# A change to a kernel

A Trainium2 kernel in raw Bass. Each change is traced through the code before it is run; then its result is given, and at the end why.

## The inputs

From the reference program:

~~~python
D_MODEL = 1024
BATCH = 1
SEQ = 256
DEPTH = 1
N_MEM = 256
DA_HEADS = 4
DA_HEAD_DIM = 64
DA_V_DIM = 2 * DA_HEAD_DIM
DA_WIDTH = DA_HEADS * 2 * DA_HEAD_DIM
ROPE_THETA = 10000.0
Q_BLOCK = 128
SSM_WIDTH = 512
SSM_GROUP = 16
SSM_GROUPS = SSM_WIDTH // SSM_GROUP
SSM_STATE = 64
X_HEADS = 4
X_HEAD_DIM = D_MODEL // X_HEADS
N_EXPERTS = 32
TOP_K = 4
D_FF = D_MODEL
SWIGLU_LIMIT = 7.0
SWIGLU_ALPHA = 1.702
MOE_BLOCK = 256
EPS = 1e-6
IN_WIDTH = 3 * DA_WIDTH + SSM_WIDTH + 2 * D_MODEL
IN_SPLITS = (DA_WIDTH, 2 * DA_WIDTH, 3 * DA_WIDTH, 3 * DA_WIDTH + SSM_WIDTH, 3 * DA_WIDTH + SSM_WIDTH + D_MODEL)
kernel_name = 'hybrid_diffattn_s5_moe_encoder_layer'
~~~

The reference program's inputs, by name, type and shape:

~~~text
x: float32 [1, 256, 1024]
mem: float32 [1, 256, 1024]
norm_mix_g: float32 [1, 1024]
w_in: float32 [1, 1024, 4096]
lambda_q1: float32 [1, 64]
lambda_k1: float32 [1, 64]
lambda_q2: float32 [1, 64]
lambda_k2: float32 [1, 64]
subln_g: float32 [1, 128]
ssm_a_re: float32 [1, 2, 32, 64]
ssm_a_im: float32 [1, 2, 32, 64]
ssm_log_dt: float32 [1, 2, 32]
ssm_b_re: float32 [1, 2, 32, 64, 16]
ssm_b_im: float32 [1, 2, 32, 64, 16]
ssm_c_re: float32 [1, 2, 32, 16, 64]
ssm_c_im: float32 [1, 2, 32, 16, 64]
ssm_d: float32 [1, 512]
w_glu: float32 [1, 512, 1024]
w_branch_attn: float32 [1, 512, 1024]
w_branch_ssm: float32 [1, 512, 1024]
w_mix_out: float32 [1, 1024, 1024]
norm_cross_g: float32 [1, 1024]
norm_mem_g: float32 [1, 1024]
w_xq: float32 [1, 1024, 1024]
w_xkv: float32 [1, 1024, 2048]
w_xo: float32 [1, 1024, 1024]
norm_ffn_g: float32 [1, 1024]
w_router: float32 [1, 1024, 32]
b_router: float32 [1, 32]
w_e1: float32 [1, 32, 1024, 2048]
b_e1: float32 [1, 32, 2048]
w_e2: float32 [1, 32, 1024, 1024]
b_e2: float32 [1, 32, 1024]
norm_final_g: float32 [1024]
~~~

## The kernel

This version passes the check below. Parts that the changes do not touch are left out, as marked.

~~~python
from contextlib import ExitStack
import concourse.bass as bass
from concourse import mybir
F32 = mybir.dt.float32
I32 = mybir.dt.int32
ALU = mybir.AluOpType
ACT = mybir.ActivationFunctionType
AX = mybir.AxisListType
P = 128
D = 1024
L = 256
KD = D // P
NT = L // P
HEADS = 4
DH = 64
WA = 512
G, NS, HG = 32, 64, 16
TC = 8
NC = L // TC
NE, TOPK = 32, 4
SLOTS = 64
EXTRA = (L * TOPK - 1) // SLOTS
# ... lines 23 to 33 left out
C_ONE = C_UP + P
C_BLK = C_ONE + P
C_M16 = C_BLK + P
# ... lines 37 to 40 left out
C_END = C_TRI + NE
# ... lines 42 to 58 left out
def build(nc, T, out):
    ctx = ExitStack()
    with ctx:
        def sb(name, cols, parts=P, dt=F32):
            return ctx.enter_context(nc.sbuf_tensor(name, [parts, cols], dt))
        def sem(name):
            return ctx.enter_context(nc.semaphore(name))
        ring = sb("ring", 8 * 2048 + 8 * 1024)
# ... lines 67 to 74 left out
        bbar = ring[:, 22528:23552].rearrange("p (c g h) -> p c g h", c=2, g=G)
        tmp_v = ring[:, 23552:24064].rearrange("p (g h) -> p g h", g=G)
# ... lines 77 to 86 left out
        con = sb("con", C_END)
# ... lines 88 to 90 left out
        h3 = hres[:, :].rearrange("p (t n) -> p t n", t=NT)
        hnt = sb("hnt", KD * L)
        hnT = hnt[:, :].rearrange("p (k l) -> p k l", k=KD)
        a1 = sb("a1", 2048)
# ... lines 95 to 110 left out
        on = t1[:, 1024:2048].rearrange("p (t h e) -> p t h e", t=NT, h=HEADS)
        memT = t3[:, :].rearrange("p (k l) -> p k l", k=KD)
        mkT = t2[:, :].rearrange("p (k l) -> p k l", k=KD)
        mn = hnt[:, :].rearrange("p (t n) -> p t n", t=NT)
        mvn = t1[:, :].rearrange("p (t n) -> p t n", t=NT)
        big = sb("big", 1024 + 4 * HG)
        kT1 = big[:, 0:1024].rearrange("p (h l) -> p h l", h=HEADS)
        tap0 = big[:, 1024:].rearrange("p (j h) -> p j h", j=4)
# ... lines 119 to 122 left out
        ct = ct_[:, :].rearrange("p (c j n) -> p c j n", c=2, j=4)
# ... lines 124 to 129 left out
        graw = ring[0:4 * KD, 16384:16384 + P]
        gains = sb("gains", 4 * KD)
        st = sb("st", 64)
        lamb = sb("lamb", 4 * DH)
        lam8 = sb("lam8", 2 * 2 * 2 * G)
        sm = sb("sm", 3 * NT * 4 + 8)
        idx = sb("idx", NE + EXTRA + 2, dt=I32)
# ... lines 137 to 143 stand in the diff
        s_out = sem("out_written"); s_dskip = sem("d_loaded")
        s_slot = [sem(f"slot{i}_loaded") for i in range(STAGE)]
        s_used = sem("slots_used")
        s_v = sem("dve_step"); s_a = sem("act_step"); s_p = sem("pool_step")
        names = """root tile0 epsv ssq u4r usb dtl mag red trig tabsrc tabp taba bspl vev utp uta ctp cta scp smx pex pwv wtp wta pvp on
            otp ota lamx laml bp s5wd kp kta k0p kse kz ltp lta ltv zp zka zkv ztp zva zvv scan enta entv mka mva
            sgm bav yp ygel ytp graw yta gls osv bsv mh xqa xsp xmx xex xpn xtp xta xop xoa xh lgp lgv lex msk
            rkp rkv gdv gdp gda cup cuv ovp ovi hn3 gfin accd rope gates qkp qka sumsq normed tokp
            tokv""".split()
        S = {n: sem(n) for n in names}
        s_w1 = [sem(f"w1_chunk{k}_loaded") for k in range(KD)]
        s_w2 = [sem(f"w2_pair{k}_loaded") for k in range(KD // 2)]
        m_sel = sem("block_selected"); m_selw = sem("block_weighted"); m_x = sem("block_gathered")
        m_xn = sem("block_tokens_copied"); m_xt = sem("block_tokens_turned"); m_xT = sem("block_tokens_ready")
        m_w1u = sem("w1_chunks_consumed"); m_w2u = sem("w2_pairs_consumed"); m_st = sem("scatter_transposed")
        m_gs = sem("scatter_ready"); m_g2 = sem("gate_clamped"); m_sig = sem("gate_sigmoid"); m_act = sem("hidden_ready")
        m_at = sem("hidden_turned"); m_hT = sem("hidden_turned_ready"); m_y = sem("y_ready"); m_v = sem("block_dve_step")
        m_sc = sem("scattered")
        cols = {"u": ("w_in", 3 * WA), "q": ("w_in", 0), "k": ("w_in", WA), "v": ("w_in", 2 * WA)}
        SLABS = [(n, *cols[n], D) for n in "uqkv"]
        for n, w, c0, rows, count in (("ga", "w_in", 4 * WA, D, 2), ("gs", "w_in", 6 * WA, D, 2), ("mk", "w_xkv", 0, D, 2),
                                      ("mv", "w_xkv", D, D, 2), ("ba", "w_branch_attn", 0, WA, 2), ("gl", "w_glu", 0, WA, 2),
                                      ("bs", "w_branch_ssm", 0, WA, 2), ("mx", "w_mix_out", 0, D, 2),
                                      ("xq", "w_xq", 0, D, 2), ("xo", "w_xo", 0, D, 2)):
# ... lines 168 to 172 left out
        def slab_done(eng, name):
            eng.wait_ge(s_used, SLAB_END[name])
        w1_dram = T["w_e1"].rearrange("a e (k p) n -> (a e) k p n", p=P)
        w2_dram = T["w_e2"].rearrange("a e (k p) n -> (a e) p k n", p=P)
# ... lines 177 to 205 left out
        offs = part(6400, NE + EXTRA + 1)
# ... lines 207 to 209 left out
        ovf = part(6552, 2 * EXTRA + 1)
# ... lines 211 to 213 left out
        blk = part(7176, 2 * EXTRA + 1)[0:NE]
        p2 = a1[:, :].rearrange("p (h t l) -> p h t l", h=HEADS, t=NT)
# ... lines 216 to 218 left out
        gfin = t1[:, 0:D]
        be1 = t3
        gffn = wi_[:, :]
        be2 = t2[:, 0:D]
# ... lines 223 to 229 stand in the diff
            for i, (slab, w, r, c) in enumerate(SLOT_USES):
                if i >= STAGE:
                    sp.wait_ge(s_used, i - STAGE + 1)
                src = T[w][0, r:r + WA, c:c + WA].rearrange("(k p) n -> p k n", p=P)
                sp.dma_start(slot[i % STAGE], src).then_inc(s_slot[i % STAGE], 16)
                if i + 1 == SLAB_END["xq1"]:
                    sp.wait_ge(S["ytp"], 1)
                    for k in range(KD):
                        load_w1(sp, None, k)
                    for k in range(KD // 2):
                        load_w2(sp, None, k)
            def refill(it, e):
                for k in range(KD):
                    sp.wait_ge(m_w1u, KD * (it - 1) + k + 1)
                    load_w1(sp, e, k)
                for kk in range(KD // 2):
                    sp.wait_ge(m_w2u, (KD // 2) * (it - 1) + kk + 1)
                    load_w2(sp, e, kk)
            with sp.Fori(1, NE) as e:
# ... lines 249 to 260 stand in the diff
            def link(ins):
                steps[0] += 1
                ins.then_inc(s_p, 1)
                pool.wait_ge(s_p, steps[0])
# ... lines 265 to 267 left out
            pool.dma_start(are, T["ssm_a_re"].rearrange("a d g p -> g (a d) p")).then_inc(s_small, 16)
            pool.dma_start(aim, T["ssm_a_im"].rearrange("a d g p -> g (a d) p")).then_inc(s_small, 16)
            pool.dma_start(ldt, T["ssm_log_dt"].rearrange("a d g -> g (a d)"),
                           allow_slow_non_contiguous=True).then_inc(s_small, 16)
            pool.wait_ge(S["graw"], 1)
            for c, n in enumerate(("ssm_c_re", "ssm_c_im")):
                for d in range(2):
                    dst = craw[:, c, :, d * NS:(d + 1) * NS]
                    src = T[n][0, d].rearrange("(j a) h p -> (a h) j p", j=4)
                    pool.dma_start(dst, src).then_inc(s_craw, 16)
            for c, n in enumerate(("ssm_b_re", "ssm_b_im")):
                for d in range(2):
                    pool.dma_start(braw[d * NS:(d + 1) * NS, c], T[n][0, d].rearrange("g p h -> p g h")).then_inc(s_braw, 16)
            for i, n in enumerate(("lambda_q1", "lambda_k1", "lambda_q2", "lambda_k2")):
                pool.dma_start(lamb[:, i * DH:(i + 1) * DH], T[n].broadcast_to([P, DH])).then_inc(s_lamb, 16)
            pool.dma_start(st[:, 32:33], T["subln_g"].rearrange("a p -> p a"), allow_slow_non_contiguous=True).then_inc(s_dskip, 16)
            pool.dma_start(st[:, 36:40], T["ssm_d"].rearrange("a (j p) -> p (a j)", p=P),
# ... lines 285 to 287 left out
            cr = ct[:, 0].rearrange("p j (a h) -> p (j a) h", h=HG)
            cn = ct[:, 1].rearrange("p j (a h) -> p (j a) h", h=HG)
            for t in range(TC):
                lr = wpow[:, 0, t, :].unsqueeze(2).to_broadcast([P, G, HG])
                li = wpow[:, 1, t, :].unsqueeze(2).to_broadcast([P, G, HG])
# ... lines 293 to 302 left out
            pool.dma_start(mn, T["mem"].rearrange("a (t p) n -> p (a t) n", p=P)).then_inc(s_mem, 16)
            pool.wait_ge(S["kse"], 1)
            pool.dma_start(taps_dram[:, :, 128:144].rearrange("(j a) h n -> (a h) j n", j=4), tap0).then_inc(s_tap0, 16)
            pool.wait_ge(s_tap0, 16)
            pool.wait_ge(s_tapw, 8 * 16)
            for t in range(TC):
                pool.dma_start(toep[HG * t:HG * (t + 1)],
                               taps_dram[:, :, HG * (TC - t):HG * (TC - t) + P].rearrange("g h n -> h g n")).then_inc(s_toep, 16)
            slab_done(pool, "bs1")
            pool.dma_start(gffn, T["norm_ffn_g"].broadcast_to([P, D])).then_inc(s_gf, 16)
            pool.dma_start(wr, T["w_router"].rearrange("a (k p) e -> p (a k) e", p=P)).then_inc(s_rt, 16)
            pool.wait_ge(S["xop"], 2)
            pool.dma_start(brt, T["b_router"].broadcast_to([P, NE])).then_inc(s_rt, 16)
            pool.memset(t2[:, 0:D], 0.0)
            link(pool.memset(t3[:, :], 0.0))
            pool.dma_start(t3[0:NE, :], T["b_e1"].rearrange("a e n -> (a e) n")).then_inc(s_b1, 16)
            pool.dma_start(t2[0:NE, 0:D], T["b_e2"].rearrange("a e n -> (a e) n")).then_inc(s_b1, 16)
            pool.dma_start(gfin, T["norm_final_g"].rearrange("(a n) -> a n", a=1).broadcast_to([P, D])).then_inc(s_gf, 16)
# ... lines 321 to 325 left out
        def _(pe):
            readers = [[], [], [], []]
            slots_used = [0]
            def take(u, *who):
                for name, n in readers[u]:
                    pe.wait_ge(S[name], n)
                readers[u] = list(who)
# ... lines 333 to 363 left out
            def turn_some(src, i, u, norm):
                pe.wait_ge(S["normed"], NT * (norm + 1))
# ... lines 366 to 371 left out
            def turn_tile(src, t, u, norm):
                pe.wait_ge(S["normed"], NT * norm + t + 1)
# ... lines 374 to 403 left out
            pe.wait_ge(s_con, 16)
            pe.wait_ge(s_gain, 64)
# ... lines 406 to 429 left out
            take(PC, ("uta", 1))
# ... lines 431 to 434 left out
            for n, src, u in ((1, qn, PD), (2, kn, PC)):
                pe.wait_ge(S["rope"], n)
                take(u, ("qka", n))
# ... lines 438 to 441 left out
            def scores(h):
                take(PD, ("smx", h + 1), ("pex", 4 * (h + 1)))
# ... lines 444 to 449 left out
            def turn_probs(h):
                pe.wait_ge(S["pwv"], h + 1)
                take(PC, ("wta", h + 1))
# ... lines 453 to 456 left out
            def values(h):
                pe.wait_ge(S["wta"], h + 1)
                if h == 0:
                    take(PA, ("on", 1))
                for t in range(NT):
                    for k in range(NT):
# ... lines 463 to 468 stand in the diff
            flipped("ga1", PB, hnT, ("gates", 2))
            turn_probs(0)
            scores(1)
# ... lines 472 to 480 left out
            pe.wait_ge(S["bspl"], 1)
            take(PB, ("kta", 1))
            for a in range(8):
                for c in range(2):
                    for j in range(4):
# ... lines 486 to 497 stand in the diff
            for r in range(8):
                u, read = ((PB, "lta"), (PD, "ltv"))[r % 2]
                take(u, (read, r // 2 + 1))
# ... lines 501 to 506 left out
            for i, (u, read) in enumerate(((PB, "zka"), (PD, "zkv"))):
                take(u, (read, 1))
# ... lines 509 to 513 left out
            turn_some(mn, 0, PC, 1)
            for i, (u, read) in enumerate(((PB, "zka"), (PD, "zkv"))):
                pe.wait_ge(S[read], 1)
                take(u, ("zva", 2 * i + 2), ("zvv", 2 * i + 2))
# ... lines 518 to 523 left out
            turn_some(mn, 1, PA, 1)
            pe.wait_ge(S["tokv"], 4)
            flipped("mk0", PC, memT, ("mka", 1))
            flipped("mk1", PD, memT, ("mka", 2))
            pe.wait_ge(S["on"], 2)
            take(PA, ("ota", 1))
            for h in range(HEADS):
# ... lines 531 to 537 stand in the diff
            pe.wait_ge(S["entv"], 1)
            take(PD, ("ygel", 1))
            for a in range(8):
                for i in range(3):
# ... lines 542 to 546 left out
            last.then_inc(S["yp"], 1)
            natural("mv1", PC, memT, ("mva", 2))
            pe.wait_ge(S["ygel"], 1)
            take(PA, ("yta", 1))
# ... lines 551 to 556 stand in the diff
            flipped("gl1", PD, yT, ("gls", 1))
            flipped("ba1", PA, oT, ("bav", 2))
            pe.wait_ge(S["osv"], 1)
            flipped("bs0", PB, osT, ("bsv", 2))
# ... lines 561 to 567 left out
            take(PC, ("xqa", 1))
            take(PD, ("xqa", 2))
# ... lines 570 to 576 left out
            for i, u in enumerate((PA, PB)):
                pe.wait_ge(S["xqa"], i + 1)
                take(u, ("xmx", i + 1), ("xex", 4 * (i + 1)))
# ... lines 580 to 586 left out
            for i, u in enumerate((PC, PD)):
                pe.wait_ge(S["xpn"], i + 1)
                take(u, ("xta", i + 1))
# ... lines 590 to 595 left out
            pe.wait_ge(S["mva"], 2)
# ... lines 597 to 611 left out
            def route(t):
                pe.wait_ge(S["tokv"], 7 + t)
                take(PB, ("lgv", t + 1))
# ... lines 615 to 623 left out
            take(PD, ("rkv", 1))
            up = con[:, C_UP:C_UP + P]
# ... lines 626 to 632 left out
            take(PA, ("gda", 1))
# ... lines 634 to 639 left out
                        last = pe.matmul(pt[PD][SLOTS * n:SLOTS * (n + 1), 0:512], sel[:, t, :],
                                         xn[:, t, 512 * n:512 * (n + 1)], start=(t == 0), stop=(t == NT - 1))
                last.then_inc(m_x, 1)
            def turn_block():
# ... lines 644 to 651 stand in the diff
            def start_output():
                take(PA)
                take(PB)
                pe.wait_ge(s_b1, 32)
                for t in range(NT):
                    for n in range(2):
                        acc = pt[(PA, PB)[t]][:, 512 * n:512 * (n + 1)]
                        pe.matmul(acc, ident, h3[:, t, 512 * n:512 * (n + 1)], start=True, stop=False)
# ... lines 660 to 665 left out
            pe.matmul(pt[PD][0:NE, 513:514], con[0:NE, C_TRI:C_TRI + NE], nbx[:, 0:1], start=True, stop=True).then_inc(S["cup"], 1)
# ... lines 667 to 669 left out
            pe.matmul(pt[PD][:, 512:512 + 2 * EXTRA + 1], ones[0:NE, :], blk[:, :], start=True, stop=True).then_inc(S["ovp"], 1)
            take(PC)
            def block_of(it, first=False):
                pe.wait_ge(m_xT, it + 1)
                for b in range(2):
                    for g in range(2):
                        pe.matmul(pt[PC][SLOTS * g:SLOTS * (g + 1), 512 * b:512 * (b + 1)], ecol,
                                  be1[:, D * b + 512 * g:D * b + 512 * (g + 1)], start=True, stop=False)
                for k in range(KD):
                    pe.wait_ge(s_w1[k], 16 * (it + 1))
                    for b in range(2):
                        for g in range(2):
                            last = pe.matmul(pt[PC][SLOTS * g:SLOTS * (g + 1), 512 * b:512 * (b + 1)], xT[:, k % 4, k // 4],
                                             w1[:, k, D * b + 512 * g:D * b + 512 * (g + 1)], start=False, stop=(k == KD - 1))
                    last.then_inc(m_w1u, 1)
                pe.wait_ge(m_sel, it + 2)
                gather()
                pe.wait_ge(m_selw, it + 1)
                if not first:
                    pe.wait_ge(m_y, it)
                for n in range(2):
                    for t in range(NT):
                        last = turn(pt[PD][:, 512 + P * (NT * n + t):512 + P * (NT * n + t + 1)],
                                    selw[:, t, SLOTS * (1 - n):SLOTS * (3 - n)])
                last.then_inc(m_st, 1)
                if first:
                    start_output().then_inc(m_sc, 1)
                else:
                    pe.wait_ge(m_gs, it)
                    scatter(False).then_inc(m_sc, 1)
                pe.wait_ge(m_act, it + 1)
                for c in range(4):
                    last = turn(pt[PC][:, P * c:P * (c + 1)], hact[:, P * c:P * (c + 1)])
                last.then_inc(m_at, 1)
                pe.wait_ge(m_xn, it + 2)
                turn_block()
                pe.wait_ge(m_hT, it + 1)
                pe.wait_ge(m_gs, it + 1)
                for k in range(KD):
                    if k % 2 == 0:
                        pe.wait_ge(s_w2[k // 2], 16 * (it + 1))
                    for n in range(2):
                        last = pe.matmul(pt[PD][SLOTS * n:SLOTS * (n + 1), 512:1024], hT[:, k % 4, k // 4],
                                         w2[:, k, 512 * n:512 * (n + 1)], start=(k == 0), stop=(k == KD - 1))
                    if k % 2:
                        last.then_inc(m_w2u, 1)
            block_of(0, first=True)
            with pe.Fori(1, NE) as e:
# ... lines 718 to 729 stand in the diff
                act.activation(scratch, src, ACT.Square, accum_out=st[:, col:col + 1]).then_inc(S["sumsq"], 1)
            def root(src, dst, n, width, count=None):
                if count is not None:
                    act.wait_ge(S["sumsq"], count)
                act.activation(st[:, dst:dst + n], st[:, src:src + n], ACT.Sqrt, scale=1.0 / width,
                               bias=st[:, 60:61]).then_inc(S["root"], 1)
            def copy(dst, src):
# ... lines 737 to 746 stand in the diff
            act.wait_ge(S["lamx"], 1)
            act.activation(st[:, 43:45], st[:, 41:43], ACT.Exp).then_inc(S["laml"], 1)
            act.wait_ge(S["mag"], 1)
# ... lines 750 to 753 left out
            slab_done(act, "u")
            copy(usb, unit(PA, "p (t n) -> p t n", t=NT)).then_inc(S["usb"], 1)
# ... lines 756 to 760 left out
            copy(wi_[:, 0:512], pt[PC][:, 0:512])
            copy(lam8[:, 0:2 * G], pt[PC][:, 512:512 + 2 * G]).then_inc(S["taba"], 1)
            act.wait_ge(S["ctp"], 1)
            copy(ct_[:, 0:512], pt[PD][:, 0:512])
            act.activation(ct_[:, 512:1024], pt[PD][:, 512:1024], ACT.Copy, scale=-1.0).then_inc(S["cta"], 1)
            act.wait_ge(s_u4, 8 * 16)
            copy(u5, u4.rearrange("p t (a h) -> p a t h", a=8)).then_inc(S["u4r"], 1)
            slab_done(act, "v")
            copy(vn, unit(PB, "p (t n) -> p t n", t=NT)).then_inc(S["vev"], 1)
            act.wait_ge(S["utp"], 1)
            copy(uT_[:, :], unit(PC)).then_inc(S["uta"], 1)
            slab_done(act, "ga0")
            act.wait_ge(S["tabp"], 1)
            copy(a1[:, 0:1024], unit(PA)).then_inc(S["gates"], 1)
            act.wait_ge(S["qkp"], 1)
            copy(t2[:, 1024:2048], unit(PD)).then_inc(S["qka"], 1)
            act.wait_ge(S["qkp"], 2)
            act.wait_ge(S["kz"], 1)
            copy(t3[0:DH, 0:1024], pt[PC][0:DH, :])
            copy(big[DH:P, 0:1024], pt[PC][DH:P, :]).then_inc(S["qka"], 1)
# ... lines 781 to 789 left out
            def copy_probs(h):
# ... lines 791 to 793 left out
                copy(wT[:, h % 2], pt[PC][:, 0:512].rearrange("p (k l) -> p k l", k=NT)).then_inc(S["wta"], 1)
            exps(0)
            slab_done(act, "ga1")
            copy(a1[:, 1024:2048], unit(PB)).then_inc(S["gates"], 1)
            copy_probs(0)
            exps(1)
            slab_done(act, "gs0")
            copy(a2[:, 0:1024], unit(PB)).then_inc(S["gates"], 1)
            copy_probs(1)
            exps(2)
            slab_done(act, "gs1")
            copy(a2[:, 1024:2048], unit(PB)).then_inc(S["gates"], 1)
# ... lines 806 to 808 left out
            copy(t1[:, 1024:2048], unit(PB)).then_inc(S["kta"], 1)
            act.wait_ge(S["kta"], 1)
            for j in range(4):
# ... lines 812 to 825 stand in the diff
            copy(ring[:, 22528:23552], unit(PB)).then_inc(S["zka"], 1)
            for i, u in enumerate((PB, PD)):
                act.wait_ge(S["ztp"], i + 1)
                for c in range(2):
                    src = pt[u][0:NS, :].rearrange("p (a c j k) -> p c k j a", a=4, c=2, j=4)[:, c]
                    dst = zst[0:NS, :, c, :].rearrange("p k (j a) -> p k j a", j=4)[:, :, :, 4 * i:4 * i + 4]
                    copy(dst, src).then_inc(S["zva"], 1)
            act.wait_ge(S["ssq"], 1)
            root(20, 46, 8, 2 * DH)
            act.activation(a1[:, :], a1[:, :], ACT.Sigmoid)
            act.activation(a2[:, :], a2[:, :], ACT.Sigmoid).then_inc(S["sgm"], 1)
            for i, u in enumerate((PC, PD)):
                slab_done(act, f"mk{i}")
# ... lines 839 to 849 stand in the diff
            copy(mvn[:, :, 512:1024], unit(PC, "p (t n) -> p t n", t=NT)).then_inc(S["mva"], 1)
            act.wait_ge(S["ytp"], 1)
            for j in range(4):
                last = copy(yT[:, j].rearrange("p (k t) -> p t k", t=TC),
                            unit(PA, "p (t j k) -> p j t k", t=TC, j=4)[:, j])
            last.then_inc(S["yta"], 1)
            slab_done(act, "gl1")
            act.activation(glu_flat, unit(PD), ACT.Sigmoid).then_inc(S["gls"], 1)
            for t in range(NT):
                act.wait_ge(S["mh"], t + 1)
                square(h3[:, t], t3[:, 0:D], 8 + t)
                root(8 + t, 10 + t, 1, D, 2 * NT + t + 1)
            for i, u in enumerate((PC, PD)):
                slab_done(act, f"xq{i}")
                copy(a2[:, 1024 * i:1024 * (i + 1)], unit(u)).then_inc(S["xqa"], 1)
            for i, u in enumerate((PA, PB)):
                act.wait_ge(S["xmx"], i + 1)
                for hh in range(2):
                    for t in range(NT):
                        n = 2 * hh + t
                        act.activation(p2[:, 2 * i + hh, t], pt[u][:, 512 * hh + L * t:512 * hh + L * (t + 1)], ACT.Exp,
                                       bias=sm[:, 4 * i + n:4 * i + n + 1], scale=(D // HEADS) ** -0.5,
                                       accum_out=sm[:, 8 + 4 * i + n:9 + 4 * i + n]).then_inc(S["xex"], 1)
            for i, u in enumerate((PC, PD)):
                act.wait_ge(S["xtp"], i + 1)
                copy(t3[:, 1024 * i:1024 * (i + 1)], unit(u)).then_inc(S["xta"], 1)
# ... lines 876 to 881 stand in the diff
                root(12 + t, 14 + t, 1, D, 3 * NT + t + 1)
            for t in range(NT):
                act.wait_ge(S["msk"], t + 1)
                act.activation(gate[:, t, :], lg[:, t, :], ACT.Exp, bias=pse[:, 0, t:t + 1]).then_inc(S["lex"], 1)
            act.wait_ge(S["gdp"], 1)
            copy(gT[0:NE], pt[PA][0:NE, 0:L]).then_inc(S["gda"], 1)
            def block_of(it):
                act.wait_ge(m_g2, it + 1)
                act.activation(hsg, hg, ACT.Sigmoid, scale=GATE_ALPHA).then_inc(m_sig, 1)
                act.wait_ge(m_st, it + 1)
                act.wait_ge(m_sc, it + 1)
                copy(part(4608, 512), pt[PD][:, 512:1024]).then_inc(m_gs, 1)
                act.wait_ge(m_at, it + 1)
                copy(part(3584, 512), pt[PC][:, 0:512]).then_inc(m_hT, 1)
                act.wait_ge(m_w2u, (KD // 2) * (it + 1))
                copy(ysb, pt[PD][:, 512:1024]).then_inc(m_y, 1)
            with act.Fori(0, NE) as e:
# ... lines 899 to 912 stand in the diff
            def link(ins):
                steps[0] += 1
                ins.then_inc(s_v, 1)
                dve.wait_ge(s_v, steps[0])
            def bc(x, shape):
                return x.to_broadcast(shape)
            def normed(norm, src, dst):
                col = 4 * norm
                dve.wait_ge(S["root"], (1, 2)[norm])
                link(dve.reciprocal(st[:, col + 2:col + 2 + NT], st[:, col + 2:col + 2 + NT]))
                for t in range(NT):
                    dve.tensor_scalar(dst[:, t], src[:, t], st[:, col + 2 + t:col + 3 + t], None, ALU.mult).then_inc(S["normed"], 1)
            def gained(norm, i, u, dst):
                dve.wait_ge(S["tokp"], 2 * norm + i + 1)
                g = gains[:, norm * KD + 4 * i:norm * KD + 4 * i + 4].unsqueeze(2).to_broadcast([P, 4, L])
                dve.tensor_tensor(dst[:, 4 * i:4 * i + 4], pt[u][:, :].rearrange("p (k l) -> p k l", k=4), g,
                                  ALU.mult).then_inc(S["tokv"], 1)
            def residual_tile(t, u, done):
                if t == 0:
                    dve.wait_ge(S["tile0"], {"mh": 1, "xh": 2}[done])
                else:
                    slab_done(dve, {"mh": "mx1", "xh": "xo1"}[done])
                dve.tensor_tensor(h3[:, t], h3[:, t], pt[u][:, :], ALU.add).then_inc(S[done], 1)
                dve.wait_ge(S[done], t + 1)
            def norm_tile(norm, t):
                col = 4 * norm + 2 + t
                dve.wait_ge(S["root"], 3 + 2 * (norm - 2) + t + 1)
                link(dve.reciprocal(st[:, col:col + 1], st[:, col:col + 1]))
                dve.tensor_scalar(xn[:, t], h3[:, t], st[:, col:col + 1], None, ALU.mult).then_inc(S["normed"], 1)
            def gained_tile(norm, t, u):
                dve.wait_ge(S["tokp"], 2 * norm + t + 1)
                g = gains[:, norm * KD:(norm + 1) * KD].unsqueeze(2).to_broadcast([P, KD, P])
                dve.tensor_tensor(hnT[:, :, P * t:P * (t + 1)], pt[u][:, :].rearrange("p (k l) -> p k l", k=KD), g,
                                  ALU.mult).then_inc(S["tokv"], 1)
            dve.memset(st[:, 60:61], EPS).then_inc(S["epsv"], 1)
# ... lines 948 to 961 left out
            dve.wait_ge(s_small, 48)
# ... lines 963 to 973 left out
            dve.tensor_scalar(ab, ab, TWO_PI / 4, None, ALU.add).then_inc(S["red"], 1)
# ... lines 975 to 1010 left out
            dve.wait_ge(s_con, 16)
# ... lines 1012 to 1048 left out
            last.then_inc(S["bspl"], 1)
# ... lines 1050 to 1057 left out
            link(dve.tensor_tensor(st[:, 45:46], st[:, 44:45], st[:, 43:44], ALU.subtract))
            link(dve.tensor_scalar(st[:, 45:46], st[:, 45:46], LAMBDA_INIT, None, ALU.subtract))
            link(dve.tensor_scalar(st[:, 33:34], st[:, 32:33], 1.0 - LAMBDA_INIT, None, ALU.mult))
            def row_max(h):
                dve.wait_ge(S["scp"], h + 1)
                link(dve.tensor_reduce(sm[:, 4:8], pt[PD][:, :].rearrange("p (i l) -> p i l", i=4), AX.X, ALU.max))
                dve.tensor_scalar(sm[:, 0:4], sm[:, 4:8], -DH ** -0.5, None, ALU.mult).then_inc(S["smx"], 1)
            def weigh(h):
                dve.wait_ge(S["pex"], 4 * (h + 1))
                link(dve.reciprocal(sm[:, 16:20], sm[:, 8:12]))
                link(dve.tensor_scalar(sm[:, 20:22], sm[:, 18:20], st[:, 45:46], None, ALU.mult))
                for t in range(NT):
                    link(dve.tensor_scalar(prob[:, 1, t], prob[:, 1, t], sm[:, 20 + t:21 + t], None, ALU.mult))
                for t in range(NT):
                    last = dve.scalar_tensor_tensor(prob[:, 0, t], prob[:, 0, t], sm[:, 16 + t:17 + t], prob[:, 1, t],
                                                    ALU.mult, ALU.add)
                last.then_inc(S["pwv"], 1)
            def way_in(times):
                for t in times:
                    ir, ii = (ipow[:, c, t, :].unsqueeze(2).to_broadcast([P, G, HG]) for c in range(2))
                    zr, zi = s5b[:, :, 0, t], s5b[:, :, 1, t]
                    link(dve.tensor_tensor(tmp_v, bbar[:, 0], ir, ALU.mult))
                    link(dve.tensor_tensor(zr, bbar[:, 1], ii, ALU.mult))
                    link(dve.tensor_tensor(zr, tmp_v, zr, ALU.subtract))
                    link(dve.tensor_tensor(tmp_v, bbar[:, 1], ir, ALU.mult))
                    link(dve.tensor_tensor(zi, bbar[:, 0], ii, ALU.mult))
                    last = dve.tensor_tensor(zi, tmp_v, zi, ALU.add)
                    if t < TC - 1:
                        link(last)
# ... lines 1087 to 1110 stand in the diff
            dve.tensor_copy(t1[:, 1024:2048], pt[PA][:, :]).then_inc(S["on"], 1)
# ... lines 1112 to 1118 stand in the diff
                dve.wait_ge(S["ztp"], i + 1)
                for c in range(2):
                    src = pt[u][NS:P, :].rearrange("p (a c j k) -> p c k j a", a=4, c=2, j=4)[:, c]
                    dst = zst[NS:P, :, c, :].rearrange("p k (j a) -> p k j a", j=4)[:, :, :, 4 * i:4 * i + 4]
# ... lines 1123 to 1125 left out
            dve.tensor_reduce(st[:, 20:28], t1[:, 0:1024].rearrange("p (i e) -> p i e", i=8), AX.X, ALU.add).then_inc(S["ssq"], 1)
            dve.wait_ge(S["root"], 3)
            link(dve.reciprocal(st[:, 46:54], st[:, 46:54]))
            dve.tensor_tensor(on, on, st[:, 46:54].rearrange("p (t h) -> p t h", t=NT).unsqueeze(3)
                              .to_broadcast([P, NT, HEADS, P]), ALU.mult).then_inc(S["on"], 1)
# ... lines 1131 to 1134 left out
            for k in range(1, NC):
                link(dve.tensor_tensor(prod, l8, xst[:, k - 1].unsqueeze(2).to_broadcast([P, 2, 2, G]), ALU.mult))
                link(dve.tensor_tensor(prod[:, 0], prod[:, 0], prod[:, 1], ALU.add))
                last = dve.tensor_tensor(xst[:, k], prod[:, 0], zst[:, k], ALU.add)
# ... lines 1139 to 1149 left out
            def gate_attention(i, u):
                slab_done(dve, f"ba{i}")
                dve.tensor_tensor(a1[:, 1024 * i:1024 * (i + 1)], a1[:, 1024 * i:1024 * (i + 1)], pt[u][:, :],
# ... lines 1153 to 1157 left out
            for i, u in enumerate((PB, PC)):
# ... lines 1159 to 1163 left out
                dve.tensor_tensor(a1[:, 1024 * i:1024 * (i + 1)], a1[:, 1024 * i:1024 * (i + 1)],
                                  a2[:, 1024 * i:1024 * (i + 1)], ALU.add).then_inc(S["bsv"], 1)
# ... lines 1166 to 1171 left out
            for i, u in enumerate((PA, PB)):
                dve.wait_ge(S["xsp"], i + 1)
                link(dve.tensor_reduce(sm[:, 24:28], pt[u][:, :].rearrange("p (i l) -> p i l", i=4), AX.X, ALU.max))
                dve.tensor_scalar(sm[:, 4 * i:4 * i + 4], sm[:, 24:28], -(D // HEADS) ** -0.5, None, ALU.mult).then_inc(S["xmx"], 1)
# ... lines 1176 to 1193 left out
            def top(t):
                dve.wait_ge(S["lgp"], t + 1)
                dve.tensor_tensor(lg[:, t], pt[PB][:, 512 * t:512 * t + NE], brt, ALU.add).then_inc(S["lgv"], 1)
# ... lines 1197 to 1217 left out
            def place(it, e, chain):
# ... lines 1219 to 1223 left out
                dve.tensor_copy(ecol, con[:, bass.ds(e, 1)].to_broadcast([P, SLOTS])).then_inc(m_sel, 1)
# ... lines 1225 to 1239 left out
            dve.tensor_copy(blk[:, 2 * EXTRA:2 * EXTRA + 1], nbx[:, 0:1]).then_inc(S["cuv"], 1)
# ... lines 1241 to 1243 left out
            tab = pt[PD][:, 512:512 + 2 * EXTRA + 1]
            link(dve.tensor_tensor(offs[:, NE:NE + EXTRA], con[:, C_IOTA:C_IOTA + EXTRA], tab[:, EXTRA:2 * EXTRA], ALU.subtract))
            link(dve.tensor_scalar(offs[:, NE:NE + EXTRA], offs[:, NE:NE + EXTRA], 1.0, float(SLOTS), ALU.add, ALU.mult))
            link(dve.tensor_scalar(ovf[:, 0:EXTRA], tab[:, 0:EXTRA], float(NE - 1), None, ALU.min))
            dve.tensor_copy(idx[:, NE:NE + EXTRA], ovf[:, 0:EXTRA])
            dve.tensor_copy(idx[:, NE + EXTRA + 1:], tab[:, 2 * EXTRA:]).then_inc(S["ovi"], 1)
            dve.wait_ge(S["ovi"], 1)
            STEPS = 3
            def block_of(it):
                n = [0]
                def chain(ins):
                    n[0] += 1
                    ins.then_inc(m_v, 1)
                    dve.wait_ge(m_v, it * STEPS + n[0])
                for t in range(NT):
                    last = dve.tensor_scalar(selw[:, t, SLOTS:2 * SLOTS], io, pse[:, 0, t:t + 1], pse[:, 1, t:t + 1],
                                             ALU.is_equal, ALU.mult)
                last.then_inc(m_selw, 1)
                dve.wait_ge(m_selw, it + 1)
                dve.wait_ge(m_w1u, KD * it + 1)
                place(it + 1, dve.value_load(idx[0:1, bass.ds(it + 1, 1)], min_val=0, max_val=NE - 1), chain)
                dve.wait_ge(m_w1u, KD * (it + 1))
                dve.tensor_scalar(hg, pt[PC][:, 0:512], GATE_MAX, None, ALU.min).then_inc(m_g2, 1)
                chain(dve.tensor_scalar(hl, pt[PC][:, 512:1024], GATE_MAX, -GATE_MAX, ALU.min, ALU.max))
                chain(dve.scalar_tensor_tensor(hgl, hl, 1.0, hg, ALU.add, ALU.mult))
                dve.wait_ge(m_sig, it + 1)
                dve.tensor_tensor(hact, hgl, hsg, ALU.mult).then_inc(m_act, 1)
                dve.wait_ge(m_x, it + 2)
                dve.tensor_copy(xgn, pt[PD][:, 0:512]).then_inc(m_xn, 1)
                dve.wait_ge(m_xt, it + 2)
                dve.tensor_copy(part(512, 512), pt[PD][:, 0:512]).then_inc(m_xT, 1)
                assert n[0] == STEPS
# ... lines 1276 to 1288 stand in the diff
        "ssm_a_re", "ssm_a_im", "ssm_log_dt", "ssm_b_re", "ssm_b_im", "ssm_c_re", "ssm_c_im", "ssm_d", "w_glu",
        "w_branch_attn", "w_branch_ssm", "w_mix_out", "norm_cross_g", "norm_mem_g", "w_xq", "w_xkv", "w_xo",
        "norm_ffn_g", "w_router", "b_router", "w_e1", "b_e1", "w_e2", "b_e2", "norm_final_g"]
def kernel(**inputs):
# ... lines 1293 to 1297 left out
    arrays, T = {}, {}
    for name in _INS:
        a = _np.ascontiguousarray(inputs[name])
        arrays[f"in_{name}"] = a
        T[name] = nc.dram_tensor(f"in_{name}", a.shape, _mybir.dt.from_np(a.dtype), kind="ExternalInput").ap()
    arrays["consts"] = constants()
    T["consts"] = nc.dram_tensor("consts", (P, C_END), F32, kind="ExternalInput").ap()
    out = nc.dram_tensor("out_dram", (1, L, D), F32, kind="ExternalOutput").ap()
    build(nc, T, out)
    r = _run(nc, [arrays], core_ids=[0])
    return r.results[0]["out_dram"]
~~~

## The check

Each version is built for the chip and then run in the instruction-level simulator with its race detector on. The run must end, and the outputs must be finite and agree with the reference within bounds. A version can fail by a data race, a semaphore race, a deadlock, NaN or inf, wrong values, a read of memory that it has not written, or a refusal by the build. The simulator fills memory that was never written with NaN and refuses most reads of bytes that still belong to an earlier tile. The race detector takes semaphore waits and drains, with what follows from them, as order. Queue order serves between TensorE's matmuls and transposes, except in the row-tile case below; on another engine it does not order a compute instruction's write after an earlier compute instruction's read, whatever the distance. It also counts as data races, when nothing orders them, two engines on one PSUM bank and 32-partition quadrant, reads included; two matmuls from different row tiles of one tiling mode into one bank and quadrant; and two Pool instructions in which different Q7 cores both read or both write the same 16 partitions, the cores being counted from each operand's start partition. A wait on an engine's compute instruction covers its earlier compute instructions. Most reads of SBUF or PSUM bytes last written under another tensor's name are refused, padding included.

## Change 1, to the kernel above

~~~diff
--- before.py
+++ after.py
@@ -137,7 +137,7 @@
         pt = [ctx.enter_context(nc.psum_tensor(f"pt{i}", [P, 1024], F32)) for i in range(4)]
         PA, PB, PC, PD = range(4)
         taps_dram = nc.dram_tensor("taps_dram", [G, HG, 272], F32, kind="Internal").ap()
-        s_con = sem("const_loaded"); s_x = sem("x_loaded"); s_gain = sem("gains_loaded"); s_small = sem("s5_small_loaded")
+        s_con = sem("const_loaded"); s_x = [sem(f"x_tile{t}_loaded") for t in range(NT)]; s_gain = sem("gains_loaded"); s_small = sem("s5_small_loaded")
         s_braw = sem("b_loaded"); s_craw = sem("c_loaded"); s_lamb = sem("lambda_loaded"); s_mem = sem("mem_loaded")
         s_u4 = sem("u4_regrouped"); s_tapw = sem("taps_written"); s_tap0 = sem("lag0_taps_written"); s_toep = sem("toeplitz_loaded")
         s_rt = sem("router_loaded"); s_b1 = sem("expert_bias_loaded"); s_gf = sem("final_gain_loaded")
@@ -223,7 +223,8 @@
         brt = t1[:, 1024:1024 + NE]
         @block.sync
         def _(sp):
-            sp.dma_start(h3, T["x"].rearrange("a (t p) n -> p (a t) n", p=P)).then_inc(s_x, 16)
+            for t in range(NT):
+                sp.dma_start(h3[:, t], T["x"][0, P * t:P * (t + 1)]).then_inc(s_x[t], 16)
             sp.dma_start(con[:, :], T["consts"]).then_inc(s_con, 16)
             for i, n in enumerate(("norm_mix_g", "norm_mem_g", "norm_cross_g", "norm_ffn_g")):
                 sp.dma_start(graw[i * KD:(i + 1) * KD], T[n].rearrange("a (k p) -> (a k) p", p=P)).then_inc(s_gain, 16)
@@ -249,12 +250,14 @@
                 refill(e, e)
             sp.wait_ge(S["ovi"], 1)
             n_extra = sp.value_load(idx[0:1, NE + EXTRA + 1:NE + EXTRA + 2], min_val=0, max_val=EXTRA)
-            with sp.Fori(0, EXTRA) as j:
-                with sp.If(n_extra > j):
-                    refill(NE + j, sp.value_load(idx[0:1, bass.ds(NE + j, 1)], min_val=0, max_val=NE - 1))
-            sp.wait_ge(S["gfin"], NT)
-            sp.dma_start(out.rearrange("a (t p) n -> p (a t) n", p=P), h3).then_inc(s_out, 16)
-            sp.wait_ge(s_out, 16)
+            with sp.If(n_extra > 0):
+                with sp.Fori(0, EXTRA) as j:
+                    with sp.If(n_extra > j):
+                        refill(NE + j, sp.value_load(idx[0:1, bass.ds(NE + j, 1)], min_val=0, max_val=NE - 1))
+            for t in range(NT):
+                sp.wait_ge(S["gfin"], t + 1)
+                sp.dma_start(out[0, P * t:P * (t + 1)], h3[:, t]).then_inc(s_out, 16)
+            sp.wait_ge(s_out, 16 * NT)
         @block.gpsimd
         def _(pool):
             steps = [0]
@@ -463,6 +466,13 @@
                         last = pe.matmul(pt[PA][:, 512 * t + P * h:512 * t + P * (h + 1)], wT[:, h % 2, k, P * t:P * (t + 1)],
                                          vn[:, k, P * h:P * (h + 1)], start=(k == 0), stop=(k == NT - 1))
                 last.then_inc(S["pvp"], 1)
+            pe.wait_ge(S["bspl"], 1)
+            take(PC, ("kse", 1))
+            for j in range(4):
+                for c in range(2):
+                    last = pe.matmul(pt[PC][:, P * j:P * (j + 1)], bbar[:, c, 8 * j:8 * j + 8], ct[:, c, j],
+                                     start=(c == 0), stop=(c == 1))
+            last.then_inc(S["k0p"], 1)
             pe.wait_ge(S["qka"], 2)
             pe.wait_ge(S["vev"], 1)
             scores(0)
@@ -486,12 +496,6 @@
                         last = pe.matmul(pt[PB][32 * j:32 * (j + 1), P * a:P * (a + 1)], bsplit[:, c, 8 * j + a],
                                          s5w[:, c, 8 * j + a], start=(c == 0), stop=(c == 1))
             last.then_inc(S["kp"], 1)
-            take(PC, ("kse", 1))
-            for j in range(4):
-                for c in range(2):
-                    last = pe.matmul(pt[PC][:, P * j:P * (j + 1)], bbar[:, c, 8 * j:8 * j + 8], ct[:, c, j],
-                                     start=(c == 0), stop=(c == 1))
-            last.then_inc(S["k0p"], 1)
             values(2)
             turn_probs(3)
             pe.wait_ge(S["bp"], 1)
@@ -531,7 +535,6 @@
                 for t in range(NT):
                     last = turn(pt[PA][:, L * h + P * t:L * h + P * (t + 1)], on[:, t, h])
             last.then_inc(S["otp"], 1)
-            pe.wait_ge(S["ota"], 1)
             natural("mv0", PB, memT, ("mva", 1))
             pe.wait_ge(s_toep, TC * 16)
             pe.wait_ge(S["enta"], 2)
@@ -551,6 +554,7 @@
             for t in range(TC):
                 last = turn(pt[PA][:, P * t:P * (t + 1)], y4[:, t])
             last.then_inc(S["ytp"], 1)
+            pe.wait_ge(S["ota"], 1)
             flipped("ba0", PB, oT, ("bav", 1))
             pe.wait_ge(S["yta"], 1)
             flipped("gl0", PC, yT, ("osv", 1))
@@ -644,8 +648,8 @@
                 for c in range(4):
                     last = turn(pt[PD][:, P * c:P * (c + 1)], xgn[:, P * c:P * (c + 1)])
                 last.then_inc(m_xt, 1)
-            def scatter(stop):
-                for t in range(NT):
+            def scatter(stop, tiles=range(NT)):
+                for t in tiles:
                     for n in range(2):
                         last = pe.matmul(pt[(PA, PB)[t]][:, 512 * n:512 * (n + 1)], gsc[:, n, t], ysb, start=False, stop=stop)
                 return last
@@ -718,12 +722,14 @@
                 block_of(e)
             pe.wait_ge(S["ovi"], 1)
             n_extra = pe.value_load(idx[0:1, NE + EXTRA + 1:NE + EXTRA + 2], min_val=0, max_val=EXTRA)
-            with pe.Fori(0, EXTRA) as j:
-                with pe.If(n_extra > j):
-                    block_of(NE + j)
+            with pe.If(n_extra > 0):
+                with pe.Fori(0, EXTRA) as j:
+                    with pe.If(n_extra > j):
+                        block_of(NE + j)
             pe.wait_ge(m_y, NE + n_extra)
             pe.wait_ge(m_gs, NE + n_extra)
-            scatter(True).then_inc(S["accd"], 1)
+            for t in range(NT):
+                scatter(True, (t,)).then_inc(S["accd"], 1)
         @block.scalar
         def _(act):
             def square(src, scratch, col):
@@ -737,10 +743,11 @@
                 return act.activation(dst, src, ACT.Copy)
             def unit(u, pat=None, **kw):
                 return pt[u][:, :] if pat is None else pt[u][:, :].rearrange(pat, **kw)
-            act.wait_ge(s_x, 16)
+            act.wait_ge(S["epsv"], 1)
+            act.activation(st[:, 61:62], st[:, 60:61], ACT.Sqrt)
             for t in range(NT):
+                act.wait_ge(s_x[t], 16)
                 square(h3[:, t], hnT_flat[:, t * D:(t + 1) * D], t)
-            act.wait_ge(S["epsv"], 1)
             root(0, 2, NT, D, NT)
             act.wait_ge(s_small, 48)
             act.activation(prep[:, 258:260], prep[:, 256:258], ACT.Exp).then_inc(S["dtl"], 1)
@@ -812,14 +819,15 @@
                 for d in range(2):
                     act.dma_start(taps_dram[8 * j:8 * j + 8, :, 144 * d:144 * d + P].rearrange("a h n -> h a n"),
                                   taps[32 * j + HG * d:32 * j + HG * (d + 1)]).then_inc(s_tapw, 16)
-            act.wait_ge(s_mem, 16)
-            for t in range(NT):
-                square(mn[:, t], ring[:, 20480 + t * D:20480 + (t + 1) * D], 4 + t)
-            root(4, 6, NT, D, 2 * NT)
             copy_probs(3)
             for r in range(0, 8, 2):
                 act.wait_ge(S["ltp"], r + 1)
                 copy(ring[:, 8192 + 1024 * r:8192 + 1024 * (r + 1)], unit(PB)).then_inc(S["lta"], 1)
+                if r < 2 * NT:
+                    t = r // 2
+                    act.wait_ge(s_mem, 16)
+                    square(mn[:, t], ring[:, 20480 + t * D:20480 + (t + 1) * D], 4 + t)
+            root(4, 6, NT, D, 2 * NT)
             act.wait_ge(S["zp"], 1)
             act.wait_ge(S["k0p"], 1)
             act.wait_ge(S["kse"], 1)
@@ -839,11 +847,11 @@
                 copy(t2[:, 1024 * i:1024 * (i + 1)], unit(u)).then_inc(S["mka"], 1)
             act.wait_ge(S["otp"], 1)
             act.activation(wi_[:, :], unit(PA), ACT.Copy, scale=st[:, 33:34]).then_inc(S["ota"], 1)
-            slab_done(act, "mv0")
-            copy(mvn[:, :, 0:512], unit(PB, "p (t n) -> p t n", t=NT)).then_inc(S["mva"], 1)
             act.wait_ge(S["scan"], 1)
             for c in range(2):
                 copy(enter[0:NS, c, :, 1:NC], xst[0:NS, 0:NC - 1, c, :].rearrange("p k g -> p g k")).then_inc(S["enta"], 1)
+            slab_done(act, "mv0")
+            copy(mvn[:, :, 0:512], unit(PB, "p (t n) -> p t n", t=NT)).then_inc(S["mva"], 1)
             act.wait_ge(S["yp"], 1)
             act.activation(y4, unit(PD, "p (a t h) -> p t a h", a=8, t=TC), ACT.Gelu_apprx_tanh).then_inc(S["ygel"], 1)
             slab_done(act, "mv1")
@@ -876,6 +884,7 @@
             for i, u in enumerate((PA, PB)):
                 act.wait_ge(S["xop"], i + 1)
                 copy(hnt[:, 1024 * i:1024 * (i + 1)], unit(u)).then_inc(S["xoa"], 1)
+            act.activation(st[:, 61:62], st[:, 60:61], ACT.Sqrt)
             for t in range(NT):
                 act.wait_ge(S["xh"], t + 1)
                 square(h3[:, t], a1[:, 0:D], 12 + t)
@@ -899,14 +908,15 @@
                 block_of(e)
             act.wait_ge(S["ovi"], 1)
             n_extra = act.value_load(idx[0:1, NE + EXTRA + 1:NE + EXTRA + 2], min_val=0, max_val=EXTRA)
-            with act.Fori(0, EXTRA) as j:
-                with act.If(n_extra > j):
-                    block_of(NE + j)
-            act.wait_ge(S["accd"], 1)
+            with act.If(n_extra > 0):
+                with act.Fori(0, EXTRA) as j:
+                    with act.If(n_extra > j):
+                        block_of(NE + j)
+            act.activation(st[:, 61:62], st[:, 60:61], ACT.Sqrt)
             for t in range(NT):
-                square(pt[(PA, PB)[t]][:, :], a1[:, 0:D], 16 + t)
-                act.wait_ge(S["sumsq"], 4 * NT + t + 1)
-            root(16, 18, NT, D)
+                act.wait_ge(S["accd"], t + 1)
+                square(pt[(PA, PB)[t]][:, :], a1[:, t * D:(t + 1) * D], 16 + t)
+                root(16 + t, 18 + t, 1, D, 4 * NT + t + 1)
         @block.vector
         def _(dve):
             steps = [0]
@@ -1087,24 +1097,29 @@
                     else:
                         last.then_inc(S["bp"], 1)
                         dve.wait_ge(S["bp"], 1)
+            def lag0():
+                dve.wait_ge(S["k0p"], 1)
+                k0 = tmp_v.rearrange("p (j a) h -> p j a h", j=4)
+                bm = con[:, C_BLK:C_BLK + P].rearrange("p (a h) -> p a h", a=8).unsqueeze(1).to_broadcast([P, 4, 8, HG])
+                link(dve.tensor_tensor(k0, pt[PC][:, 0:512].rearrange("p (j a h) -> p j a h", j=4, a=8), bm, ALU.mult))
+                k0s = lamb[:, 0:64].rearrange("p (j h) -> p j h", j=4)
+                link(dve.tensor_reduce(k0s, k0.rearrange("p j a h -> p j h a"), AX.X, ALU.add))
+                for j in range(4):
+                    last = dve.scalar_tensor_tensor(tap0[:, j], con[:, C_M16:C_M16 + HG], st[:, 36 + j:37 + j],
+                                                    k0s[:, j], ALU.mult, ALU.add)
+                last.then_inc(S["kse"], 1)
+                dve.wait_ge(S["kse"], 1)
             dve.wait_ge(S["tabp"], 1)
             for h, times in enumerate((range(0, 3), range(3, 6), range(6, TC), ())):
                 row_max(h)
                 weigh(h)
+                if h == 0:
+                    lag0()
                 way_in(times)
-            dve.wait_ge(S["k0p"], 1)
-            k0 = tmp_v.rearrange("p (j a) h -> p j a h", j=4)
-            bm = con[:, C_BLK:C_BLK + P].rearrange("p (a h) -> p a h", a=8).unsqueeze(1).to_broadcast([P, 4, 8, HG])
-            link(dve.tensor_tensor(k0, pt[PC][:, 0:512].rearrange("p (j a h) -> p j a h", j=4, a=8), bm, ALU.mult))
-            k0s = lamb[:, 0:64].rearrange("p (j h) -> p j h", j=4)
-            link(dve.tensor_reduce(k0s, k0.rearrange("p j a h -> p j h a"), AX.X, ALU.add))
-            for j in range(4):
-                last = dve.scalar_tensor_tensor(tap0[:, j], con[:, C_M16:C_M16 + HG], st[:, 36 + j:37 + j],
-                                                k0s[:, j], ALU.mult, ALU.add)
-            last.then_inc(S["kse"], 1)
             for r in range(1, 8, 2):
                 dve.wait_ge(S["ltp"], r + 1)
                 dve.tensor_copy(ring[:, 8192 + 1024 * r:8192 + 1024 * (r + 1)], pt[PD][:, :]).then_inc(S["ltv"], 1)
+            normed(1, mn, mn)
             dve.wait_ge(S["pvp"], HEADS)
             dve.wait_ge(S["wtp"], HEADS)
             dve.wait_ge(s_tapw, 8 * 16)
@@ -1112,7 +1127,6 @@
             dve.wait_ge(S["on"], 1)
             dve.wait_ge(S["zp"], 2)
             dve.tensor_copy(ring[:, 23552:24576], pt[PD][:, :]).then_inc(S["zkv"], 1)
-            normed(1, mn, mn)
             dve.wait_ge(S["wta"], HEADS)
             gained(1, 0, PC, memT)
             for i, u in enumerate((PB, PD)):
@@ -1276,13 +1290,14 @@
             with dve.Fori(0, NE) as e:
                 block_of(e)
             n_extra = dve.value_load(idx[0:1, NE + EXTRA + 1:NE + EXTRA + 2], min_val=0, max_val=EXTRA)
-            with dve.Fori(0, EXTRA) as j:
-                with dve.If(n_extra > j):
-                    block_of(NE + j)
+            with dve.If(n_extra > 0):
+                with dve.Fori(0, EXTRA) as j:
+                    with dve.If(n_extra > j):
+                        block_of(NE + j)
             dve.wait_ge(s_gf, 32)
-            dve.wait_ge(S["root"], 8)
-            link(dve.reciprocal(st[:, 18:18 + NT], st[:, 18:18 + NT]))
             for t in range(NT):
+                dve.wait_ge(S["root"], 8 + t)
+                link(dve.reciprocal(st[:, 18 + t:19 + t], st[:, 18 + t:19 + t]))
                 dve.scalar_tensor_tensor(h3[:, t], pt[(PA, PB)[t]][:, :], st[:, 18 + t:19 + t], gfin, ALU.mult,
                                          ALU.mult).then_inc(S["gfin"], 1)
 _INS = ["x", "mem", "norm_mix_g", "w_in", "lambda_q1", "lambda_k1", "lambda_q2", "lambda_k2", "subln_g",
~~~

### Trace

1. The hunks, in order.
 - `s_x` becomes two semaphores, and SP loads `h3[:, t]` one tile at a time.
 - The extra-block loops of SP, PE, ACT and DVE get an outer `If(n_extra > 0)`.
 - The output leaves in two DMAs; `s_out` is awaited at 32.
 - The lag-0 matmul (PC, columns 0:512) moves ahead of `scores(0)`.
 - The `ota` wait on PE moves after the `y4` turns.
 - `scatter` takes a tile list; `accd` is raised twice.
 - ACT gets three Sqrt calls into `st[:, 61:62]`. Its memory squares move into the `lta` loop. `enta` precedes the `mv0` copy. The final square and root go tile by tile.
 - DVE gets `lag0()` after `weigh(0)`, an earlier `normed(1)`, and a final reciprocal per tile.

2. x load. ACT waits `s_x[0]`, squares tile 0, waits `s_x[1]`, squares tile 1; `root` then waits `sumsq` 2. DVE `normed(0)` waits `root` 1, so both tiles have landed by then. Each semaphore has one DMA, so 16 means complete. Any use of `s_x` on left-out lines cannot be checked.

3. Sqrt into column 61. The source `st[:, 60:61]` is written before `epsv`, which ACT now awaits first. Are the three writes of column 61 ordered? Between the first and second, ACT waits on its own later `sumsq` values; between second and third lie the waits for `sumsq` 7 and 8. A wait on a later ACT compute instruction covers the earlier compute ones. No printed line uses column 61 otherwise.

4. Lag-0 matmul inputs. It reads `bbar` and `ct`. `bspl` is awaited right before it, and is raised after `bbar` was used for the split. For `ct`: ACT fills it from PD and raises `cta`. PE then takes PD for `qn`. Whichever take of PD sits between, the chain through `readers[PD]` passes the copy that emptied PD. The take call for `ctp` is left out, but a refill of PD by `qn` must follow that reader. Can `bspl` need a later PE step? DVE raises it before `row_max(0)`, the first consumer of `scores(0)`; the moved wait stands just before `scores(0)`, and no printed line makes `bspl` need it.

5. PC turnover. `take(PC, ("kse", 1))` waits `qka` 2, raised on the later of two ACT copies of PC. The matmuls fill PC[0:512] and raise `k0p`. The next taker is `turn_probs(0)`: it first waits `pwv` 1, then `kse` 1. DVE order is `row_max(0)`, `weigh(0)` raising `pwv`, `lag0()` waiting `k0p` and raising `kse`. Needed from PE: `k0p`, then `scores(0)`. Both are issued before `turn_probs(0)`, so no cycle. At `turn_probs(3)` the PC reader is now `wta` 3; the old `kse` wait has already been met.

6. `lag0` buffers. It writes `tmp_v` (ring 23552:24064); the reduce that reads it is linked, and `kse` is awaited before `way_in(range(0, 3))` rewrites it. Its `k0s` overwrites `lamb[:, 0:64]`; the lambda results have already passed through `laml` to linked DVE operations. `st[:, 36:40]` needs its DMA: the old `lag0` had no own wait and every line from `row_max` to it is printed, so the covering wait lies in lines before `row_max`, still ahead of the new place. The `tap0` columns of `big` lie past the 1024 that hold `kT1`.

7. Who relied on `kse` being raised after all of `way_in`? ACT overwrites `bbar` (ring 22528:23552) with `zka` after `zp` 1, `k0p` and `kse`. `way_in` at h = 2 still reads `bbar` after `kse` is 1. But `zp` is a PE increment after `pe.wait_ge(S["bp"], 1)`, and `bp` is raised by the last `way_in` instruction, behind linked reads. So `zp` carries that order. PE's own read is covered by `k0p`.

8. Pool also waits on `kse`, then fills `toep`. Could it overwrite tables that `way_in` still reads? It still waits `s_tapw` 128. Those DMAs follow `kta` on ACT; the three lines ahead of the `kta` copy are left out, so whether `exps(3)` (hence `smx` 4) precedes it is not printed. The place of `toep` is not printed either; no visible overlap arises.

9. Memory squares. Trips r = 0, 2, 4, 6: t = 0 at r = 0, t = 1 at r = 2, none at 4 and 6. Scratch is ring 20480:22528; the `lta`/`ltv` targets are 8192:16384, `zka`/`zkv` start at 22528. `root(4, ...)` waits `sumsq` 4 and raises `root` to 2. DVE `normed(1)` waits that after its ltv copies r = 1, 3, 5, 7. ACT needs `ltp` 7, and PE needs at most `ltv` 3 for the last PD refill: met before DVE blocks. The in-place write of `mn` follows the squares through `root` 2. `turn_some(mn, 0, PC, 1)` still waits `normed` 4. `pvp` concerns `PA`, `wtp` and `s_tapw` concern `t1`, and all three stay ahead of the `on` copy.

10. `ota` wait. `natural("mv0", PB, memT, ...)` does not read `oT`. `take(PA, ("yta", 1))` waits `ota` before the turns overwrite PA, and the moved wait precedes `flipped("ba0", PB, oT, ...)`. Both uses remain covered.

11. `enta` before `mva` 1. ACT waits `scan`, a DVE result from zst and earlier PE work. PE queues `mv0` and then waits `enta` 2; neither needs `mva` 1 first. The `enter` write loses the `mv0` slab order, but that matmul reads `memT` and a weight slot. Where `enter` lies is left out. The `mvn` copy writes `t1` parts formerly holding `on`; PE's turns are done by `otp`.

12. Outer `If`. With `n_extra` 0 the inner loop did nothing; with more, the same blocks run. All four engines test the same loaded value, and PE still waits `m_y` and `m_gs` at `NE + n_extra`.

13. Tail. PE scatters t = 0 into PA, `accd` 1; t = 1 into PB, `accd` 2. ACT reads PA while PE writes PB: separate `pt` tensors of two 2 KiB banks each. The Trainium skill on PSUM says different banks run clean. `root(16, 18, 1, D, 9)` then raises `root` 8; the second waits `sumsq` 10 and gives 9. Count: 1, 2, 3, then 4 to 7 for two tile norms, so 8 and 9 fit DVE's `8 + t`.

14. DVE reads PA after `root` 8, so after ACT's read of PA (`sumsq` 9 was awaited), while ACT may read PB. Scratch is `a1[:, 0:D]` and `a1[:, D:2D]`, size 2048, exact. Does `ysb` or `gsc` lie in `a1`, still read by scatter t = 1? `gsc` is filled through `part(4608, 512)`, and offsets run past 7176, beyond `a1`'s 2048 columns; `part`'s base is left out.

15. Output. DVE raises `gfin` per tile; SP sends the tile whose count is reached while DVE writes the other. The total wait of 32 matches two increments of 16.

16. Weighing. No step reached a fault. The riskiest new order is `kse` before `way_in`, closed for `bbar` by `act.wait_ge(S["zp"], 1)` behind PE's `bp` wait. Remaining doubt is with unprinted placements of `toep`, `enter` and the MoE scratch. The forecast is a pass.

Verdict before the run: it passes the check (chance of passing: 86 in 100).

### Result

The version passed the check.

## Why change 1 passed

A near version failed with a semaphore race:

~~~text
SemaphoreRace: Activation (I-2203) waits for semaphore $101 x_loaded >= 16, which can be met by SP (I-52) (incremented it to 16) and also by SP (I-53) (incremented it to 32): on hardware the wait may pass after either.
~~~

From that version to this one:

~~~diff
--- before.py
+++ after.py
@@ -138,5 +138,5 @@
         PA, PB, PC, PD = range(4)
         taps_dram = nc.dram_tensor("taps_dram", [G, HG, 272], F32, kind="Internal").ap()
-        s_con = sem("const_loaded"); s_x = sem("x_loaded"); s_gain = sem("gains_loaded"); s_small = sem("s5_small_loaded")
+        s_con = sem("const_loaded"); s_x = [sem(f"x_tile{t}_loaded") for t in range(NT)]; s_gain = sem("gains_loaded"); s_small = sem("s5_small_loaded")
         s_braw = sem("b_loaded"); s_craw = sem("c_loaded"); s_lamb = sem("lambda_loaded"); s_mem = sem("mem_loaded")
         s_u4 = sem("u4_regrouped"); s_tapw = sem("taps_written"); s_tap0 = sem("lag0_taps_written"); s_toep = sem("toeplitz_loaded")
@@ -225,5 +225,5 @@
         def _(sp):
             for t in range(NT):
-                sp.dma_start(h3[:, t], T["x"][0, P * t:P * (t + 1)]).then_inc(s_x, 16)
+                sp.dma_start(h3[:, t], T["x"][0, P * t:P * (t + 1)]).then_inc(s_x[t], 16)
             sp.dma_start(con[:, :], T["consts"]).then_inc(s_con, 16)
             for i, n in enumerate(("norm_mix_g", "norm_mem_g", "norm_cross_g", "norm_ffn_g")):
@@ -747,5 +747,5 @@
             act.activation(st[:, 61:62], st[:, 60:61], ACT.Sqrt)
             for t in range(NT):
-                act.wait_ge(s_x, 16 * (t + 1))
+                act.wait_ge(s_x[t], 16)
                 square(h3[:, t], hnT_flat[:, t * D:(t + 1) * D], t)
             root(0, 2, NT, D, NT)
~~~

The easiest place to break was the split load of `x`. SP now issues two DMAs back to back, with no wait between them. Each raises its own semaphore through `.then_inc(s_x[t], 16)`, and ACT waits `act.wait_ge(s_x[t], 16)` before it squares `h3[:, t]`. Only one DMA can bring either semaphore to 16.

In the near version both loads raised one `s_x`, and ACT waited `16 * (t + 1)`. The message names that wait at 16: SP (I-52) takes `x_loaded` to 16 and SP (I-53) takes it to 32, so either could meet it.

The Trainium skill on DMA gives the rule and the chip side. A DMA's 16 is counted from SDMA engines that finish independently, so increments of tile 1's load can fill the count while part of tile 0 is still missing. It asks for one semaphore per in-flight slot. The three differing places are the declaration, the increment and the wait. The kernel before the change had one DMA on `s_x`, so its wait at 16 was exact.

The early `kse` is safe for `bbar`: ACT's `zka` copy still waits `zp`, and PE raises that only after `pe.wait_ge(S["bp"], 1)`, behind the last `way_in`.

The trace in hindsight. The words "the moved wait" in step 4 are off, since the diff adds a `bspl` wait and keeps the old one before `take(PB, ("kta", 1))`. Step 2 decides the case: "Each semaphore has one DMA, so 16 means complete." It closes the very fault of the near version, though step 16 ranks the `kse` order as riskier. Recounted, the final roots are 8 and 9, the final `sumsq` waits 9 and 10, and `s_out` reaches 32.

Steps 2, 4, 6, 8, 11 and 14 rest partly on left-out lines. Step 14 takes `gsc` to be what the copy into `part(4608, 512)` fills, which is a guess, and never places `ysb`. The pass settles for the checker the doubts about `toep`, `enter` and the `a1` scratch; no run shows them on a chip.

To carry over. When one load is split into several DMAs in flight together, check that each awaited DMA has its own semaphore, or that the only wait is for the sum of all of them.
